# A change to a kernel

A Trainium2 kernel in raw Bass. Each change is traced through the code before it is run; then its result is given, and at the end why.

## The inputs

From the reference program:

~~~python
D_MODEL = 2048
BATCH = 1
SEQ = 256
DEPTH = 2
N_MIXERS = 2
POOL_WINDOWS = (2, 4, 8, 16)
N_POOL_GROUPS = 4
POOL_GROUP_DIM = D_MODEL // N_POOL_GROUPS
ATTN_PATTERNS = ((128, 1), (512, 4), (2048, 16))
N_ATTN_GROUPS = 3
HEAD_DIM = 128
N_SLOTS = 8
GROUP_WIDTH = N_SLOTS * HEAD_DIM
QKV_WIDTH = 3 * N_ATTN_GROUPS * GROUP_WIDTH
BLOCK = 128
N_TOTAL_HEADS = N_ATTN_GROUPS * N_SLOTS
D_FF = 4 * D_MODEL
LN_EPS = 1e-5
DEEPNORM_ALPHA = (2 * DEPTH) ** 0.25
DEEPNORM_BETA = (8 * DEPTH) ** -0.25
N_POOL_LAYERS = (DEPTH + 1) // 2
N_ATTN_LAYERS = DEPTH // 2
DEPTH_2 = 1
MIX_WIDTH = D_MODEL
SSM_WIDTH = MIX_WIDTH // 2
SSM_GROUP = 16
SSM_GROUPS = SSM_WIDTH // SSM_GROUP
SSM_STATE = 64
DT_MIN = 1e-3
DT_MAX = 1e-1
QK_NOPE_DIM = 128
QK_ROPE_DIM = 64
V_HEAD_DIM = 128
MLA_WIDTH = MIX_WIDTH - SSM_WIDTH
MLA_HEADS = MLA_WIDTH // V_HEAD_DIM
Q_LORA_RANK = D_MODEL // 4
KV_LORA_RANK = D_MODEL // 8
ROPE_THETA = 10000.0
Q_BLOCK = 128
CONV_WIDTH = 3
RMS_EPS = 1e-6
def setup_inputs(seed=0):
    out = dict(first_inputs(seed))
    for name, value in second_inputs(seed + 1).items():
        if name != "x":
            out[name + "_2"] = value
    return out
def setup_inputs(seed=0):
    import zlib
    import numpy as np
    out = dict(_drawn_inputs(seed))
    spreads = {}
    factors = {'attn_norm_w_2': 3.322,
     'ssm_lambda_re_2': 200.0,
     'ssm_lambda_im_2': 32.088,
     'ssm_log_dt_2': 35.856,
     'ssm_b_re_2': 44.576,
     'ssm_b_im_2': 45.088,
     'ssm_c_re_2': 44.448,
     'ssm_c_im_2': 44.68,
     'ssm_b_glu_2': 3.357}
    for name, (base, spread) in spreads.items():
        noise = np.random.default_rng([zlib.crc32(name.encode()), seed]).standard_normal(out[name].shape)
        drawn = base * np.exp(spread * noise) if base else spread * noise
        out[name] = __import__('jax').numpy.asarray(drawn.astype(out[name].dtype))
    for name, factor in factors.items():
        out[name] = (out[name] * factor).astype(out[name].dtype)
    return out
~~~

## The kernel

This version passes the check below. Parts that the changes do not touch are left out, as marked.

~~~python
from contextlib import ExitStack
import concourse.bass as bass
from concourse import mybir
F32 = mybir.dt.float32
F32R = mybir.dt.float32r
I32 = mybir.dt.int32
ALU = mybir.AluOpType
ACT = mybir.ActivationFunctionType
AX = mybir.AxisListType
P = 128
T = 256
D = 2048
# ... lines 13 to 69 left out
LO0, _l = {}, 0
for _name, _n in (("mix0", 4), ("mlp0", 4), ("mix1", 4), ("attn2", 4), ("q", 1), ("kv", 1), ("mla", 2), ("ffn2", 4)):
    LO0[_name] = _l
# ... lines 73 to 117 left out
def build(nc, x_t, x_rows, gain_rows, weights, ssm_compact, ssm_skip, features, consts, dist_table, ssm_lam, positions, out):
    with ExitStack() as ctx:
# ... lines 120 to 210 left out
        kv_tmp = at("kv_tmp", 18, [P, 2, T])
        y_mix = at("y_mix", 24, [P, 8, T])
        m_prob_buf = at("m_prob_buf", 58, [P, 384])
        m_turned_buf = at("m_turned_buf", 59.5, [P, 384])
        k_rope = at("k_rope", 61, [ROPE, T])
        rope_a = at("rope_a", 62, [ROPE, T])
        mla_out = at("mla_out", 50, [P, 8, T])
        gelu_tmp = at("gelu_tmp", 65, [P, 8, T])
        gelu_hi = at("gelu_hi", 73, [P, 8, T], F32R)
        gelu_lo = at("gelu_lo", 81, [P, 8, T], F32R)
        gate_out = at("gate_out", 32, [P, 8, T])
        ssm_tmp = at("ssm_tmp", 40, [P, 8, T])
        ssm_hi = at("ssm_hi", 65, [P, 8, T], F32R)
        ssm_lo = at("ssm_lo", 32, [P, 8, T], F32R)
        mla_tmp = at("mla_tmp", 40, [P, 8, T])
        mla_hi = at("mla_hi", 0, [P, 8, T], F32R)
        mla_lo = at("mla_lo", 8, [P, 8, T], F32R)
        ps = ctx.enter_context(nc.psum_tensor("ps", [P, 8, 512], F32))
        drive_dram = nc.dram_tensor("drive_tables", (PAIRS, P, 2 * P), F32, kind="Internal").ap()
        read_dram = nc.dram_tensor("read_tables", (PAIRS, P, 3 * P), F32, kind="Internal").ap()
        def half(bank, h):
            return ps[:, bank, h * T:(h + 1) * T]
        def block_ps(b):
            return ps[:, 2 * b:2 * b + 2, :].rearrange("p b (h t) -> p (b h) t", t=T)
        def wait_used(eng, q, s=SLOTS - 1):
            eng.wait_ge(chunk_used, q * SLOTS + (SLOTS + s + 1))
        def up_quad(q0, g, per):
            return q0 if isinstance(g, int) and g == 0 else g * per + (q0 - 1)
        def m_buf(slot, a, b):
            return m_io[:, slot % 2, a:b, :].rearrange("p a t -> p (a t)")
        def fcol(name, i):
            return feat[:, bass.ds(FEAT[name] + i, 1)]
        def ccol(name, a=0, n=None, rows=P):
            n = dict(CONSTS)[name] - a if n is None else n
            return const[0:rows, CONST[name] + a:CONST[name] + a + n]
        landed = [sem(f"landed{i}") for i in range(SLOTS)]
        hi_ready, lo_ready, chunk_used = sem("hi_ready"), sem("lo_ready"), sem("chunk_used")
        x_landed = [sem(f"x_landed{i}") for i in range(4)]
        table_landed, lam_landed, out_landed = sem("table_landed"), sem("lam_landed"), sem("out_landed")
        ones_ready = sem("ones_ready")
        x_hi_ready, x_lo_ready, resid_landed, resid_ready = sem("x_hi_ready"), sem("x_lo_ready"), sem("resid_landed"), sem("resid_ready")
        tail_done, tok_var, tok_std, tok_xc, tok_turned, tok_y, x_scaled, row_used = (
            sem(n) for n in ("tail_done", "tok_var", "tok_std", "tok_xc", "tok_turned", "tok_y", "x_scaled", "row_used"))
        rows_landed = {n: sem("rows_landed_" + n) for n in ("mix0", "mlp0", "mix1", "mlp1", "final")}
        rows_biased, rows_squared, first_rstd = sem("rows_biased"), sem("rows_squared"), sem("first_rstd")
        block_free = sem("block_free")
        down_free = sem("down_free")
        tile_summed = sem("tile_summed")
        hidden_ready, hidden_hi, hidden_lo = sem("hidden_ready"), sem("hidden_hi"), sem("hidden_lo")
        conv_start, conv_done, sig_ready = sem("conv_start"), sem("conv_done"), sem("sig_ready")
        pad_ready, summed, pooled, pooled_hi, pooled_lo = (sem(n) for n in ("pad_ready", "summed", "pooled", "pooled_hi", "pooled_lo"))
        y_hi, y_lo, powers_ready = sem("y_hi"), sem("y_lo"), sem("powers_ready")
        norm_sq, norm_var, norm_std, norm_y, norm_hi, norm_lo = (
            sem(n) for n in ("norm_sq", "norm_var", "norm_std", "norm_y", "norm_hi", "norm_lo"))
        qk_summed, v_ready = sem("qk_summed"), sem("v_ready")
        scores_done, shift_ready, exp_done, prob_ready = sem("scores_done"), sem("shift_ready"), sem("exp_done"), sem("prob_ready")
        turned, turned_copied, head_done, head_hi, head_lo = (sem(n) for n in ("turned", "turned_copied", "head_done", "head_hi", "head_lo"))
        compact_landed, skip_landed, job_ready, job_turned, job_lags, job_copied, lags_copied, inner_ready, tables_stored, inner_stored = (
            sem(n) for n in ("compact_landed", "skip_landed", "job_ready", "job_turned", "job_lags", "job_copied", "lags_copied",
                             "inner_ready", "tables_stored", "inner_stored"))
        drive_landed = [sem(f"drive_landed{i}") for i in range(3)]
        read_landed, fill_free = sem("read_landed"), sem("fill_free")
        angles_ready, trig_ready, table_ready = sem("angles_ready"), sem("trig_ready"), sem("table_ready")
        drive_done, state_copied, scan_done, scan_rest_done, y_done, y_ready = (
            sem(n) for n in ("drive_done", "state_copied", "scan_done", "scan_rest_done", "y_done", "y_ready"))
        ssm_sq, ssm_var, ssm_root, ssm_high, ssm_low, y_other = (sem(n) for n in ("ssm_sq", "ssm_var", "ssm_root", "ssm_high", "ssm_low", "y_other"))
        gelu_sq, gelu_arg, gelu_sig, gelu_ready, gelu_hi_ready, gelu_lo_ready, glu_sig, gated = (
            sem(n) for n in ("gelu_sq", "gelu_arg", "gelu_sig", "gelu_ready", "gelu_hi_ready", "gelu_lo_ready", "glu_sig", "gated"))
        m_q, m_q_copied, m_kv_copied, rope_done, rope_ready, m_score, m_shift, m_exp, m_prob, m_turned, m_pt, m_out, m_out_copied = (
            sem(n) for n in ("m_q", "m_q_copied", "m_kv_copied", "rope_done", "rope_ready", "m_score", "m_shift", "m_exp", "m_prob",
                             "m_turned", "m_pt", "m_out", "m_out_copied"))
        act_steps, dve_steps, pool_steps = sem("act_steps"), sem("dve_steps"), sem("pool_steps")
        source = {"q": [(block_free, 2 + BLOCK["proj"] + 3)], "kv": [(block_free, 2 + BLOCK["proj"] + 4)],
                  "mla": [(m_out_copied, 4 * p + 4) for p in range(2)]}
        def norm_tmp(name):
            return {"q": q_tmp, "kv": kv_tmp, "mla": mla_tmp}[name][:]
        def norm_ps(name):
            return half({"q": 0, "kv": 1, "mla": 4}[name], 0)
        def down_ps(nb):
# ... lines 290 to 296 stand in the diff
            return a[:, tt, 512 * nb:512 * nb + 512]
        block = ctx.enter_context(nc.Block())
        def scan_view(pairs):
            return state[:, :, pairs, ROUND:].rearrange("p r s (j b) -> p r s j b", b=8)
        def scan_hop(eng, step, tmp, pairs, n, prev, cur, level, m):
            a, b = (tmp[:, i, 0:2 * n * m].rearrange("p (r s b) -> p r s b", r=2, s=n) for i in range(2))
            re = hop[:, level, 0:1, pairs].unsqueeze(3).to_broadcast([P, 2, n, m])
            cross = hop[:, level, 1:3, pairs].unsqueeze(3).to_broadcast([P, 2, n, m])
            step(eng.tensor_tensor(a, prev, re, ALU.mult))
            step(eng.tensor_tensor(b, prev[:, ::-1], cross, ALU.mult))
            step.settle()
            step(eng.tensor_tensor(a, a, b, ALU.add))
            step.settle()
            step(eng.tensor_tensor(cur, cur, a, ALU.add))
            step.settle()
        def scan_steps(eng, step, tmp, first, n, j0, j1):
            pairs = slice(first, first + n)
            sv = scan_view(pairs)
            for j in range(j0, j1):
                scan_hop(eng, step, tmp, pairs, n, sv[:, :, :, j - 1], sv[:, :, :, j], 0, 8)
        def scan_levels(eng, step, tmp, first, n):
            pairs = slice(first, first + n)
            ends = scan_view(pairs)[:, :, :, ROUND - 1]
            for level in range(3):
                d = 1 << level
                scan_hop(eng, step, tmp, pairs, n, ends[:, :, :, 0:8 - d], ends[:, :, :, d:8], 1 + level, 8 - d)
        def scan_carry(eng, step, tmp, first, n):
            m, pairs = ROUND - 1, slice(first, first + n)
            sv, shape = scan_view(pairs), [P, n, m, m]
            fa, fb = (tmp[:, i, 0:n * m * m].rearrange("p (s j b) -> p s j b", j=m, b=m) for i in range(2))
            for r, (pa, pb, o) in enumerate(((pow_re, pow_im, ALU.subtract), (pow_im, pow_re, ALU.add))):
                tgt = sv[:, r, :, 0:m, 1:8]
                step(eng.tensor_tensor(fa, pa[:, pairs, 0:m].unsqueeze(3).to_broadcast(shape),
                                       sv[:, 0, :, m, 0:m].unsqueeze(2).to_broadcast(shape), ALU.mult))
                step(eng.tensor_tensor(fb, pb[:, pairs, 0:m].unsqueeze(3).to_broadcast(shape),
                                       sv[:, 1, :, m, 0:m].unsqueeze(2).to_broadcast(shape), ALU.mult))
                step.settle()
                step(eng.tensor_tensor(tgt, tgt, fa, ALU.add))
                step.settle()
                step(eng.tensor_tensor(tgt, tgt, fb, o))
                step.settle()
        def scan_shift(eng, step, first, n):
            pairs = slice(first, first + n)
            step(eng.memset(state[:, :, pairs, 0:1], 0.0))
            step(eng.tensor_copy(state[:, :, pairs, 1:8], state[:, :, pairs, 8 * ROUND:8 * ROUND + 7]))
            step.settle()
        def times(eng, step, tmp, re, nim, re0, nim0, f_re, f_im, f_nim):
            for out_, fa, fb in ((re, f_re, f_im), (nim, f_nim, f_re)):
                step(eng.tensor_tensor(out_, re0, fa, ALU.mult))
                step(eng.tensor_tensor(tmp, nim0, fb, ALU.mult))
                step.settle()
                step(eng.tensor_tensor(out_, out_, tmp, ALU.add))
                step.settle()
        def copy_y(op, hf, n, rest):
            a, k = n // 4, n % 4
            banks, tiles = (slice(4, 6), slice(0, 4)) if hf == 0 else (slice(6, 7), slice(4, 6)) if rest else (slice(7, 8), slice(6, 8))
            src = ps[32 * k:32 * k + 32, banks, :].rearrange("p n (c a x) -> p (n c) a x", c=2, a=4)[:, :, a].rearrange(
                "p c (j b) -> p c j b", j=ROUND)
            dst = y_mix[32 * a:32 * a + 32, tiles, :].rearrange("p c (b j k) -> p c k j b", j=ROUND, k=STEP)[:, :, k]
            return op(dst, src, *rest)
        @block.sync
        def _(sp):
            def load(q, s, width=CW):
                sp.wait_ge(lo_ready, q * SLOTS + (s + 1))
                sp.dma_start(raw[:, s, 0:width],
                             weights[bass.ds(q * SLOTS + s, 1), :, 0:width].rearrange("a p c -> p (a c)")).then_inc(landed[s], 16)
            xv = x_t.rearrange("(n p) t -> p n t", p=P)
            for p in range(4):
                sp.dma_start(x_in[:, 4 * p:4 * p + 4, :], xv[:, 4 * p:4 * p + 4, :]).then_inc(x_landed[p], 16)
            def load_quads(q0, q1, widths=(CW,) * 4):
                with sp.Fori(q0, q1) as q:
                    for s in range(SLOTS):
                        load(q, s, widths[s])
            def load_attn(i0, i1):
                for i in range(i0, i1):
                    for s in range(SLOTS):
                        load(QUAD["attn"] + i, s, ATTN_WIDTHS[i % 3][s])
            def load_row(name):
                sp.dma_start(row[name][:], gain_rows[ROWS[name]].partition_broadcast(P)).then_inc(rows_landed[name[:-2]], 16)
# ... lines 376 to 406 left out
            sp.wait_ge(norm_lo, LO0["attn2"] + 4)
# ... lines 408 to 420 left out
            sp.wait_ge(norm_lo, LO0["ffn2"] + 4)
# ... lines 422 to 431 left out
        def _(act):
# ... lines 433 to 446 left out
            def norm_squares(name, src):
                act.wait_ge(norm_lo, LO0[name])
# ... lines 449 to 453 left out
            def norm_root(name):
                k = NORM[name]
                act.wait_ge(norm_lo, LO0[name])
# ... lines 457 to 469 left out
            def x_piece(name, y, p):
                n = 4 * TURNED[name] + p + 1
                gain, g0, bias, b0 = GAIN[name]
                if LO0[name] + p >= 2:
                    act.wait_ge(norm_lo, LO0[name] + max(0, p - 1))
# ... lines 475 to 723 left out
            def y_copies(hf, n0, n1, last):
                act.wait_ge(y_done, hf + 1)
                for n in range(n0, n1):
                    ins = copy_y(act.activation, hf, n, (ACT.Copy,))
                if last:
                    ins.then_inc(y_ready, 1)
            hi_mixer(4, 8)
            copy_u(0)
            hi_mixer(8, 10)
            for i in range(4):
                copy_state(i)
            hi_mixer(10, 12)
            copy_u(1)
            hi_mixer(12, 14)
            for i in range(4, 8):
                copy_state(i)
            hi_mixer(14, 16)
            copy_in(2)
            hi_mixer(16, 18)
            wait_used(act, *PLACE["proj", 14])
            norm_squares_ahead("q", mix_in[:, 0:4, :])
            copy_in(3)
            norm_squares_ahead("kv", mix_in[:, 4:6, :])
            hi_mixer(18, 19)
            norm_root("q")
            y_copies(0, 0, 5, False)
            norm_high("q", cq_hi)
            norm_root("kv")
            y_copies(0, 5, 8, False)
            norm_high("kv", ckv_hi)
            y_copies(0, 8, 16, True)
            def copy_q(h):
                act.wait_ge(m_q, h + 1)
                act.activation(m_buf(h, 0, 2), ps[:, 0, :], ACT.Copy).then_inc(m_q_copied, 1)
            def copy_kv(h):
                wait_used(act, *PLACE["mla", h])
                act.activation(m_buf(h, 2, 4), ps[:, 1, :], ACT.Copy).then_inc(m_kv_copied, 1)
            def exps(h):
                act.wait_ge(m_shift, h + 1)
                act.activation(m_prob_buf[:, 0:128], m_prob_buf[:, 0:128], ACT.Exp, bias=m_max[:, 0:1], scale=MLA_SCALE,
                               accum_out=m_den[:, 0:1])
                act.activation(m_prob_buf[:, 128:384], m_prob_buf[:, 128:384], ACT.Exp, bias=m_max[:, 1:2], scale=MLA_SCALE,
                               accum_out=m_den[:, 1:2]).then_inc(m_exp, 1)
            def copy_turned_mla(h):
                act.wait_ge(m_turned, h + 1)
                act.activation(m_turned_buf[:, 0:384], ps[:, 3, 0:384], ACT.Copy).then_inc(m_pt, 1)
            def copy_out(h):
                act.wait_ge(m_out, h + 1)
                act.activation(mla_out[:, h, :], half(4, 0), ACT.Copy).then_inc(m_out_copied, 1)
            def gelu(hf):
                act.wait_ge(gelu_arg, hf + 1)
                t = gelu_tmp[:, 4 * hf:4 * hf + 4, :]
                act.activation(t, t, ACT.Sigmoid).then_inc(gelu_sig, 1)
            def gelu_high(hf):
                act.wait_ge(gelu_ready, hf + 1)
                act.activation(gelu_hi[:, 4 * hf:4 * hf + 4, :], y_mix[:, 4 * hf:4 * hf + 4, :], ACT.Copy).then_inc(gelu_hi_ready, 1)
            def glu_gate(i):
                n = FILL["glu", i]
                wait_used(act, *PLACE["glu", i])
                for j in range(2):
                    ins = act.activation(gate_out[:, 2 * i + j, :], half(6 + n % 2, j), ACT.Sigmoid, bias=fcol("ssm_b_glu_2", 2 * i + j))
                ins.then_inc(glu_sig, 1)
            def gelu_square(hf):
                act.wait_ge(y_ready, 1 + hf)
                if hf:
                    act.wait_ge(y_other, 1)
                act.activation(gelu_tmp[:, 4 * hf:4 * hf + 4, :], y_mix[:, 4 * hf:4 * hf + 4, :], ACT.Square).then_inc(gelu_sq, 1)
            def gated_high(i):
                act.wait_ge(gated, i + 1)
                for k in range(2 * i, 2 * i + 2):
                    ins = act.activation(ssm_hi[:, k, :], y_mix[:, k, :], ACT.Copy, scale=fcol("ssm_out_norm_w_2", k))
                ins.then_inc(ssm_high, 1)
            copy_q(0)
            gelu_square(0)
            copy_kv(0)
            y_copies(1, 0, 8, False)
            copy_q(1)
            y_copies(1, 8, 16, True)
# ... lines 802 to 811 stand in the diff
            hi_mixer(19, 20)
            for h in range(1, N_HEADS):
                exps(h)
                if h < N_HEADS - 1:
                    copy_kv(h + 1)
                if 2 <= h <= 5:
                    glu_gate(h - 2)
                copy_turned_mla(h)
                if h < N_HEADS - 2:
                    copy_q(h + 2)
                hi_mixer(2 * h + 18, 2 * h + 19)
                if h == 6:
                    act.wait_ge(ssm_var, 1)
                    act.activation(ssm_std[:], ps[:, 5, 0:2], ACT.Sqrt, scale=1.0 / (8 * P), bias=ccol("rms_eps")).then_inc(ssm_root, 1)
                copy_out(h)
                hi_mixer(2 * h + 19, 2 * h + 20)
                if 2 <= h <= 5:
                    gated_high(h - 2)
            norm_squares("mla", mla_out)
            hi_mixer(34, 35)
            norm_root("mla")
            norm_high("mla", mla_hi)
            hi_mixer(35, 43)
            tail("ffn2", "rms_eps", y_rms, QUAD["ffn"], none=True)
            q0, b0, h0, n = QUAD["ffn"], BLOCK["ffn"], HIDDEN["ffn"], FF2 // HID
            def conv_first(g, half_):
                act.wait_ge(tile_summed, g * 8 + (WIDE["ffn"] + 4 * half_ + 4))
                if not (isinstance(g, int) and g == 0):
                    act.wait_ge(hidden_ready, g + h0)
                for nt in range(4):
                    i = g * 4 + (half_ * (FF2 // P) + nt)
                    ins = act.activation(conv[:, 4 * half_ + nt, :], up_sum[:, half_, nt, :], ACT.Identity,
                                         scale=fcol("ffn_conv_w_2", i + 2 * (2 * FF2 // P)), bias=fcol("ffn_conv_b_2", i))
                ins.then_inc(conv_start, 1)
            def gate(g):
                act.wait_ge(conv_done, g * 2 + 1)
                act.activation(gate_sig[:], conv[:, 0:4, :], ACT.Sigmoid).then_inc(sig_ready, 1)
            def ffn_split(g, last=False):
                act.wait_ge(hidden_ready, g + (h0 + 1))
                if not last and not (isinstance(g, int) and g == 0):
                    wait_used(act, g * 3 + (q0 + 1))
                act.activation(end_hi[:] if last else hid_hi[:], hid[:], ACT.Copy).then_inc(hidden_hi, 1)
            def group(g, q, last=False):
                conv_first(g, 0)
                hi1(q, 0)
                gate(g)
                for s in range(1, SLOTS):
                    hi1(q, s)
                conv_first(g, 1)
                if last:
                    ffn_split(g, True)
                hi4(q + 1)
                if not last:
                    ffn_split(g)
            hi4(q0 + 1)
            group(0, q0 + 2)
            with act.Fori(0, n - 2) as g:
                group(g + 1, g * 3 + (q0 + 4))
                hi4(g * 3 + (q0 + 6))
            group(n - 1, q0 + 3 * n - 2, True)
            for tt in range(2):
                row_sqrt("final", tt, "rms_eps")
        @block.vector
        def _(dve):
            step = Steps(dve, dve_steps)
            def lo1(q, s, width=CW):
                dve.wait_ge(hi_ready, q * SLOTS + (s + 1))
                dve.tensor_tensor(wlo[:, s, 0:width], raw[:, s, 0:width], whi[:, s, 0:width].bitcast(F32),
                                  ALU.subtract).then_inc(lo_ready, 1)
            def lo4(q, widths=(CW,) * 4):
                for s in range(SLOTS):
                    lo1(q, s, widths[s])
            def lo4_add(q, q_down, widths=(CW,) * 4):
                for s in range(SLOTS):
                    add_down(q_down, s)
                    lo1(q, s, widths[s])
            def norm(name, gain, src, dst_hi, dst_lo):
                k = NORM[name]
# ... lines 890 to 895 left out
                def lo(p):
                    dve.wait_ge(norm_hi, LO0[name] + p + 1)
                    a = slice(p * w, p * w + w)
                    dve.tensor_tensor(dst_lo[:, a, :], y[:, a, :], dst_hi[:, a, :].bitcast(F32), ALU.subtract).then_inc(norm_lo, 1)
# ... lines 900 to 945 left out
            def x_low(name, y, p):
                dve.wait_ge(norm_hi, LO0[name] + p + 1)
                a = slice(4 * p, 4 * p + 4)
                dve.tensor_tensor(xlo[:, a, :], y[:, p % 2], xhi[:, a, :].bitcast(F32), ALU.subtract).then_inc(norm_lo, 1)
# ... lines 950 to 1305 left out
            def rope(n, dst):
# ... lines 1307 to 1311 left out
                dve.tensor_tensor(dst, dst, rope_a[:], ALU.add).then_inc(rope_ready, 1)
# ... lines 1313 to 1316 left out
                step(dve.tensor_tensor(m_prob_buf[:, 0:384], ps[:, 2, 0:384], ccol("causal"), ALU.add))
                step.settle()
                step(dve.tensor_reduce(m_max[:, 0:1], m_prob_buf[:, 0:128], AX.X, ALU.max))
                step(dve.tensor_reduce(m_max[:, 1:2], m_prob_buf[:, 128:384], AX.X, ALU.max))
                step.settle()
                dve.tensor_scalar(m_max[:], m_max[:], -MLA_SCALE, None, ALU.mult).then_inc(m_shift, 1)
            def softmax_out(h):
                dve.wait_ge(m_exp, h + 1)
                step(dve.reciprocal(m_den[:], m_den[:]))
                step.settle()
                dve.tensor_scalar(m_prob_buf[:, 0:128], m_prob_buf[:, 0:128], m_den[:, 0:1], None, ALU.mult)
                dve.tensor_scalar(m_prob_buf[:, 128:384], m_prob_buf[:, 128:384], m_den[:, 1:2], None, ALU.mult).then_inc(m_prob, 1)
            def gelu_in(hf):
                k = 2.0 * (2.0 / 3.141592653589793) ** 0.5
                t = gelu_tmp[:, 4 * hf:4 * hf + 4, :]
                dve.wait_ge(gelu_sq, hf + 1)
                step(dve.tensor_scalar(t, t, 0.044715 * k, k, ALU.mult, ALU.add))
                step.settle()
                dve.tensor_tensor(t, t, y_mix[:, 4 * hf:4 * hf + 4, :], ALU.mult).then_inc(gelu_arg, 1)
            def gelu_out(hf):
                u = y_mix[:, 4 * hf:4 * hf + 4, :]
                dve.wait_ge(gelu_sig, hf + 1)
                dve.tensor_tensor(u, u, gelu_tmp[:, 4 * hf:4 * hf + 4, :], ALU.mult).then_inc(gelu_ready, 1)
            def gelu_low(hf):
                u = y_mix[:, 4 * hf:4 * hf + 4, :]
                dve.wait_ge(gelu_hi_ready, hf + 1)
                dve.tensor_tensor(gelu_lo[:, 4 * hf:4 * hf + 4, :], u, gelu_hi[:, 4 * hf:4 * hf + 4, :].bitcast(F32),
                                  ALU.subtract).then_inc(gelu_lo_ready, 1)
            def gate_y(i):
                a = slice(2 * i, 2 * i + 2)
                dve.wait_ge(glu_sig, i + 1)
                dve.sem_inc(fill_free, 1)
                dve.tensor_tensor(y_mix[:, a, :], y_mix[:, a, :], gate_out[:, a, :], ALU.mult).then_inc(gated, 1)
            def gated_low(i):
                dve.wait_ge(ssm_high, i + 1)
                for k in range(2 * i, 2 * i + 2):
                    ins = dve.scalar_tensor_tensor(out=ssm_lo[:, k, :], in0=y_mix[:, k, :], scalar=fcol("ssm_out_norm_w_2", k),
                                                   in1=ssm_hi[:, k, :].bitcast(F32), op0=ALU.mult, op1=ALU.subtract)
                ins.then_inc(ssm_low, 1)
            def ssm_scale():
                dve.wait_ge(ssm_root, 1)
                step(dve.reciprocal(ssm_rstd[:], ssm_std[:]))
                step.settle()
            def add_ssm(nb):
                wait_used(dve, *PLACE["out_ssm", 2 * nb + 1])
                for tt in range(2):
                    r = row_block(resid, tt, nb)
                    ins = dve.scalar_tensor_tensor(out=r, in0=ps[:, fill_bank("out_ssm", nb) + tt, :], scalar=ssm_rstd[:, tt:tt + 1], in1=r,
                                                   op0=ALU.mult, op1=ALU.add)
                ins.then_inc(fill_free, 1)
            lo_mixer(4, 8)
            lo_mixer(8, 10)
            dve.wait_ge(powers_ready, 1)
            dve.wait_ge(state_copied, 3)
            steps_of(0, 1, 4)
            lo_mixer(10, 11)
            steps_of(0, 4, 7)
            lo_mixer(11, 12)
            steps_of(0, 7, 8)
            scan_levels(dve, step, scan_tmp, 0, SCAN_DVE)
            lo_mixer(12, 13)
            close_scan(0)
            lo_mixer(13, 14)
            dve.wait_ge(state_copied, 7)
            steps_of(1, 1, 3)
            lo_mixer(14, 15)
            steps_of(1, 3, 6)
            lo_mixer(15, 16)
            steps_of(1, 6, 8)
            lo_mixer(16, 17)
            scan_levels(dve, step, scan_tmp, 16, SCAN_DVE)
            close_scan(1)
            lo_mixer(17, 19)
            norm("q", "mla_q_norm_w_2", mix_in[:, 0:4, :], cq_hi, cq_lo)
            norm("kv", "mla_kv_norm_w_2", mix_in[:, 4:6, :], ckv_hi, ckv_lo)
            dve.wait_ge(trig_ready, 4)
            rope(0, k_rope[:])
            dve.wait_ge(y_done, 2)
            for n in range(16):
                ins = copy_y(dve.tensor_copy, 1, n, ())
            ins.then_inc(y_other, 1)
            rope_head(0)
            gelu_in(0)
            softmax_in(0)
            rope_head(1)
            softmax_out(0)
            gelu_in(1)
            for hf in range(2):
                gelu_out(hf)
            for hf in range(2):
                gelu_low(hf)
            lo_mixer(19, 20)
            for h in range(1, N_HEADS):
                softmax_in(h)
                if h < N_HEADS - 1:
                    rope_head(h + 1)
                softmax_out(h)
                if 2 <= h <= 5:
                    gate_y(h - 2)
                lo_mixer(2 * h + 18, 2 * h + 20)
                if 2 <= h <= 5:
                    gated_low(h - 2)
                if h == 6:
                    ssm_scale()
                    add_ssm(0)
            lo_mixer(34, 35)
            add_ssm(1)
            norm("mla", "mla_out_norm_w_2", mla_out, mla_hi, mla_lo)
            for nb in range(2, 4):
                lo_mixer(31 + 2 * nb, 33 + 2 * nb)
                add_ssm(nb)
            for nb in range(2):
                lo_mixer(39 + 2 * nb, 41 + 2 * nb)
                wait_used(dve, *PLACE["out_mla", 2 * nb + 1])
                n = FILL["out_mla", nb] + 1
                add_block(nb, fill_bank("out_mla", nb), fill_free, 1, n)
            last = [(nb, (b, b + 1), PLACE["out_mla", 2 * nb + 1], TAIL["out_mla"] + nb - 1)
                    for nb, b in ((2, fill_bank("out_mla", 2)), (3, fill_bank("out_mla", 3)))]
            tail("ffn2", last, fill_free, FILL["out_mla", 2], y_rms, QUAD["ffn"], lo_at=1, none=True)
            q0, h0, n = QUAD["ffn"], HIDDEN["ffn"], FF2 // HID
            def conv_rest(g, half_):
                dve.wait_ge(conv_start, g * 2 + (half_ + 1))
                for lag, tap in ((1, 1), (2, 0)):
                    for nt in range(4):
                        i = g * 4 + (half_ * (FF2 // P) + nt)
                        o = conv[:, 4 * half_ + nt, lag:T]
                        ins = dve.scalar_tensor_tensor(out=o, in0=up_sum[:, half_, nt, 0:T - lag],
                                                       scalar=fcol("ffn_conv_w_2", i + tap * (2 * FF2 // P)), in1=o,
                                                       op0=ALU.mult, op1=ALU.add)
                        if lag == 1:
                            step(ins)
                    if lag == 1:
                        step.settle()
                ins.then_inc(conv_done, 1)
                dve.wait_ge(conv_done, g * 2 + (half_ + 1))
            def group(g, q, q_up, adds, last=False):
                gate_sum, value_sum = up_sum[:, 0], up_sum[:, 1]
                conv_rest(g, 0)
                sum_tile(value_sum, q_up, 0, 0)
                lo1(q, 0)
                dve.wait_ge(sig_ready, g + 1)
                if not (isinstance(g, int) and g == 0):
                    dve.wait_ge(hidden_lo, g + h0)
                step(dve.tensor_tensor(hid[:], conv[:, 0:4, :], gate_sig[:], ALU.mult))
                for s in range(1, SLOTS):
                    sum_tile(value_sum, q_up, s, s)
                    lo1(q, s)
                conv_rest(g, 1)
                def value():
                    step.settle()
                    dve.tensor_tensor(hid[:], hid[:], conv[:, 4:8, :], ALU.mult).then_inc(hidden_ready, 1)
                def split(hi, lo):
                    dve.wait_ge(hidden_hi, g + (h0 + 1))
                    dve.tensor_tensor(lo[:], hid[:], hi[:].bitcast(F32), ALU.subtract).then_inc(hidden_lo, 1)
                if last:
                    value()
                for s in range(SLOTS):
                    if adds:
                        add_down(q, s)
                    else:
                        sum_tile(gate_sum, q, s, s)
                    lo1(q + 1, s)
# ... lines 1479 to 1608 left out
        def _(pe):
# ... lines 1610 to 1648 left out
            def wide_first(name, q, free):
                pe.wait_ge(block_free, free)
                banks = FIRST_BANKS[name]
                for p in range(4):
                    ks = range(4 * p, 4 * p + 4)
                    pe.wait_ge(norm_hi, LO0[name] + p + 1)
# ... lines 1655 to 1661 left out
                    pe.wait_ge(norm_lo, LO0[name] + p + 1)
# ... lines 1663 to 1712 left out
            def block_first(name, q, free):
                pe.wait_ge(block_free, free)
                b = TURNED_IN[name][0]
                for p in range(4):
                    ks = range(4 * p, 4 * p + 4)
                    pe.wait_ge(norm_hi, LO0[name] + p + 1)
# ... lines 1719 to 1725 left out
                    pe.wait_ge(norm_lo, LO0[name] + p + 1)
# ... lines 1727 to 1827 left out
            def v_part(h, j):
                q = QUAD["attn"] + 3 * h
                if h == 0:
                    pe.wait_ge(norm_hi, LO0["mlp0"] + j + 1)
# ... lines 1832 to 1842 left out
                if h == 0:
                    pe.wait_ge(norm_lo, LO0["mlp0"] + j + 1)
# ... lines 1845 to 1965 left out
                quad_tile(q, i // 4 % 2, i % 4, s, 1)
            block_first("attn2", QUAD["mixer"], n0 + 1)
            for i in range(4, 6):
                proj_tile(i)
            drive(0)
            drive(1)
            for i in range(6, 10):
                proj_tile(i)
            drive(2)
            drive(3)
            for i in range(10, 13):
                proj_tile(i)
            read_out(0)
            for i in range(13, 15):
                proj_tile(i)
            norm("q", mix_in)
            norm("kv", mix_in)
            rope(mix_in[:, 6, :], 3)
            read_out(1)
            def project_q(h):
                q, s = PLACE["mla", h]
                chunk(q, s)
                for j in range(2):
                    ins = tile(half(0, j), s, j * ROPE, 192, 4, cq_hi, cq_lo)
                ins.then_inc(m_q, 1)
            def project_kv(h):
                s = PLACE["mla", h][1]
                tile(half(1, 0), s, 768, 256, 2, ckv_hi, ckv_lo)
                for tt in range(2):
                    o = ps[:, 1, T + tt * HD:T + (tt + 1) * HD]
                    for k in range(2):
                        c, t = slice(768 + k * 256 + P, 768 + k * 256 + 256), slice(tt * P, tt * P + P)
                        pe.matmul(o, ckv_hi[:, k, t], whi[:, s, c], start=k == 0, stop=False)
                        pe.matmul(o, ckv_hi[:, k, t], wlo[:, s, c], start=False, stop=False)
                        ins = pe.matmul(o, ckv_lo[:, k, t], whi[:, s, c], start=False, stop=k == 1)
                ins.then_inc(chunk_used, 1)
            def rope_q(h):
                pe.wait_ge(m_q_copied, h + 1)
                rope(m_buf(h, 1, 2))
            def mla_scores(h):
                pe.wait_ge(m_kv_copied, h + 1)
                pe.wait_ge(rope_ready, h + 2)
                q, k, turned_q = m_buf(h, 0, 1), m_buf(h, 2, 3), m_buf(h, 4, 5)
                for qt in range(2):
                    o = ps[:, 2, 128 * qt:128 + 256 * qt]
                    t, keys = slice(qt * P, qt * P + P), slice(0, P + P * qt)
                    pe.matmul(o, q[:, t], k[:, keys], start=True, stop=False)
                    ins = pe.matmul(o, turned_q[0:ROPE, t], k_rope[:, keys], start=False, stop=True)
                ins.then_inc(m_score, 1)
            def mla_turn(h):
                pe.wait_ge(m_prob, h + 1)
                for b in range(3):
                    ins = pe.transpose(ps[:, 3, b * P:(b + 1) * P], m_prob_buf[:, b * P:(b + 1) * P], ccol("ident"))
                ins.then_inc(m_turned, 1)
            def mla_mix(h):
                pe.wait_ge(m_pt, h + 1)
                pt, v = m_turned_buf, m_buf(h, 3, 4)
                pe.matmul(ps[:, 4, 0:128], v[:, 0:HD], pt[:, 0:128], start=True, stop=True)
                pe.matmul(ps[:, 4, 128:256], v[:, 0:HD], pt[:, 128:256], start=True, stop=False)
                pe.matmul(ps[:, 4, 128:256], v[:, HD:2 * HD], pt[:, 256:384], start=False, stop=True).then_inc(m_out, 1)
            def fill_glu(i, j):
                n = FILL["glu", i]
                q, s = PLACE["glu", i]
                if j == 0:
                    if i == 0:
                        pe.wait_ge(y_ready, 2)
                        pe.wait_ge(y_other, 1)
                    if n >= 2:
                        pe.wait_ge(fill_free, n - 1)
                    chunk(q, s)
                ins = tile(half(6 + n % 2, j), s, j * P, 256, 8, gelu_hi, gelu_lo, (gelu_lo_ready, 0) if i + j == 0 else None)
                if j:
                    ins.then_inc(chunk_used, 1)
            def out_rows_tile(kind, i, tt):
                hi, lo = (ssm_hi, ssm_lo) if kind == "out_ssm" else (mla_hi, mla_lo)
                k0 = 4 * (i % 2)
                return rows_tile(ps[:, fill_bank(kind, i // 2) + tt, :], PLACE[kind, i][1], tt, range(k0, k0 + 4), hi, lo, i % 2 == 0, i % 2 == 1)
            def out_ready(kind, i):
# ... lines 2044 to 2050 stand in the diff
                    pe.wait_ge(norm_lo, LO0["mla"] + i + 1)
            def out_fill(kind, i, tt):
                if tt == 0:
                    out_ready(kind, i)
                ins = out_rows_tile(kind, i, tt)
                if tt:
                    ins.then_inc(chunk_used, 1)
            def fill(h, part):
                if 1 <= h <= 4:
                    fill_glu(h - 1, part)
                elif h >= 5:
                    out_fill("out_ssm", h - 5, part)
            def ssm_squares():
                pe.wait_ge(ssm_sq, 4)
                pe.wait_ge(rope_ready, N_HEADS + 1)
                for tt in range(2):
# ... lines 2067 to 2075 stand in the diff
            project_q(1)
            for h in range(N_HEADS):
                mla_scores(h)
                if h < N_HEADS - 1:
                    rope_q(h + 1)
                    project_kv(h + 1)
                if h < N_HEADS - 2:
                    project_q(h + 2)
                    mla_turn(h)
                    fill(h, 0)
                    mla_mix(h)
                    fill(h, 1)
                elif h == N_HEADS - 2:
                    fill(h, 0)
                    ssm_squares()
                    mla_turn(h)
                    fill(h, 1)
                    mla_mix(h)
                else:
                    fill(h, 0)
                    fill(h, 1)
                    mla_turn(h)
                    out_fill("out_ssm", 3, 0)
                    mla_mix(h)
            out_fill("out_ssm", 3, 1)
            out_fill("out_ssm", 4, 0)
            out_fill("out_ssm", 4, 1)
            norm("mla", mla_out)
            for i in range(5, 8):
                for tt in range(2):
                    out_fill("out_ssm", i, tt)
            for i in range(4):
                for tt in range(2):
                    out_fill("out_mla", i, tt)
            for tt in range(2):
                for i in range(4, 8):
                    if tt == 0:
                        out_ready("out_mla", i)
                    ins = out_rows_tile("out_mla", i, tt)
                    if tt:
                        ins.then_inc(chunk_used, 2 if i == 7 else 1)
                    elif i % 2:
                        ins.then_inc(tail_done, 1)
            turn_x("ffn2", xn, fill_free, FILL["out_mla", 2] + 4, 1)
            q0, b0, h0, n = QUAD["ffn"], BLOCK["ffn"], HIDDEN["ffn"], FF2 // HID
            w0 = WIDE["ffn"]
            def up(g, quad):
                for i in range(2):
                    wide_block(quad + i, g * 8 + (w0 + 4 * i - 3))
            wide_first("ffn2", q0, b0 + 1)
            wide_block(q0 + 1, w0 + 1)
            with pe.Fori(0, n - 1) as g:
                up(g + 1, g * 3 + (q0 + 2))
                down(g * 3 + (q0 + 4), g * 8 + UNITS["ffn"], g + (h0 + 1))
            down_last(q0 + 3 * n - 1, UNITS["ffn"] + 8 * (n - 1), h0 + n, end_hi, end_lo)
def shape_constants():
    import numpy as np
    t = np.zeros((P, N_CONST), np.float32)
    def put(name, a):
        t[:a.shape[0], CONST[name]:CONST[name] + a.shape[1]] = a
    put("ident", np.eye(P))
    far = 1e37
    dist = np.zeros((P, 3 * 384), np.float32)
    lag = np.arange(T)[:, None] - np.arange(T)[None, :]
    for g, (window, dil) in enumerate(((128, 1), (512, 4), (2048, 16))):
        ok = (lag >= 0) & (lag <= window) & (lag % dil == 0)
        d = np.where(ok, lag, far)
        dist[:, 384 * g:384 * g + 128] = d[:P, :P]
        dist[:, 384 * g + 128:384 * g + 384] = d[P:, :]
    c = np.where(lag >= 0, 0.0, -far)
    put("causal", np.concatenate([c[:P, :P], c[P:, :]], axis=1))
    n = N_GROUPS * N_HEADS
    put("slope", np.broadcast_to(-np.exp2(-8.0 * np.arange(1, n + 1) / n) / ATTN_SCALE, (P, n)))
    sel, rot, h = np.zeros((P, ROPE)), np.zeros((P, ROPE)), ROPE // 2
    for i in range(ROPE):
        sel[ROPE + i, i] = 1.0
    for i in range(h):
        rot[ROPE + h + i, i] = -1.0
        rot[ROPE + i, h + i] = 1.0
# ... lines 2155 to 2247 left out
~~~

## The check

Each version is built for the chip and then run in the instruction-level simulator with its race detector on. The run must end, and the outputs must be finite and agree with the reference within bounds. A version can fail by a data race, a semaphore race, a deadlock, NaN or inf, wrong values, a read of memory that it has not written, or a refusal by the build. The simulator fills memory that was never written with NaN and refuses most reads of bytes that still belong to an earlier tile.

## Change 1, to the kernel above

~~~diff
--- before.py
+++ after.py
@@ -290,7 +290,7 @@
             return ps[:, 4 + 2 * (nb % 2):6 + 2 * (nb % 2), :]
         def fill_bank(kind, nb):
             n = FILL[kind, nb]
-            return 2 if n >= 6 and n % 2 == 0 else 6
+            return 0 if n == 5 else 2 if n >= 6 and n % 2 == 0 else 6
         def rows_of(a, nb):
             return a[:, :, 512 * nb:512 * nb + 512]
         def row_block(a, tt, nb):
@@ -802,10 +802,10 @@
             exps(0)
             copy_kv(1)
             gelu_square(1)
+            copy_turned_mla(0)
+            copy_q(2)
             gelu(0)
-            copy_turned_mla(0)
             gelu(1)
-            copy_q(2)
             gelu_high(0)
             copy_out(0)
             gelu_high(1)
@@ -2044,7 +2044,7 @@
                 n = FILL[kind, i // 2]
                 chunk(*PLACE[kind, i])
                 if i % 2 == 0:
-                    pe.wait_ge(fill_free, n if n < 6 else n - 1)
+                    pe.wait_ge(fill_free, n if n < 5 else n - 1)
                 if i < 2 and kind == "out_ssm":
                     pe.wait_ge(ssm_low, 2 * i + 2)
                 elif i < 2:
@@ -2067,9 +2067,9 @@
                     for k in range(8):
                         ins = pe.matmul(ps[:, 5, tt:tt + 1], ssm_tmp[:, k, tt * P:tt * P + P], ones[:, 0:1], start=k == 0, stop=k == 7)
                 ins.then_inc(ssm_var, 1)
+            pe.wait_ge(norm_lo, LO0["q"] + 1)
+            project_q(0)
             pe.wait_ge(norm_lo, LO0["kv"] + 1)
-            pe.wait_ge(rope_ready, 1)
-            project_q(0)
             project_kv(0)
             pe.wait_ge(y_ready, 1)
             rope_q(0)
~~~

### Trace

1. Hunks in order.
 - `fill_bank`: fill 5 (`out_ssm`, nb=1) moves from banks 6,7 to banks 0,1.
 - ACT: `copy_turned_mla(0)` and `copy_q(2)` now stand before `gelu(0)`; they touch banks 3 and 0, `m_turned_buf` and `m_io` slot 0.
 - `out_ready`: fill 5 waits `fill_free` >= 4 instead of 5.
 - PE start: `project_q(0)` now waits only `norm_lo` >= LO0["q"]+1, the kv wait stands before `project_kv(0)`, and `rope_ready >= 1` is gone.

2. Fill numbers. `gate_y` raises `fill_free` to 1..4 and `add_ssm(0..3)` to 5..8. The glu wait `n - 1` and the old `n if n < 6` fit glu = 0..3, out_ssm = 4..7, out_mla = 8..11. The FILL table itself is left out. The banks become 4→6,7; 5→0,1; 6→2,3; 7→6,7; 8→2,3.

3. Is bank 0 or 1 still live when fill 5 starts? Its first write is `fill(7, 0)`, so out_ssm chunk 2. The last writer of bank 0 is `project_q(7)`, issued at h=5. `rope_q(7)` at h=6 waits `m_q_copied` >= 8, which closes bank 0. The last writer of bank 1 is `project_kv(7)` at h=6. `mla_scores(7)` waits `m_kv_copied` >= 8 just before `fill(7, 0)`, which closes bank 1. No later `copy_q` or `copy_kv` exists.

4. Is the weaker wait enough? Banks 0,1 do not hold fill 4, so `add_ssm(0)` may still read 6,7. Fill 6 waits 5 and its banks 2,3 are drained: `m_shift`, `m_exp`, `m_prob`, `m_turned` and `m_pt` stand ahead of `mla_mix(7)`. Fill 7 returns to 6,7 and waits 6, which comes after `add_ssm(0)`. DVE alone increments, in queue order, so no foreign increment meets a wait.

5. Who reads fill 5, and who overwrites it? `add_ssm(1)` calls `fill_bank("out_ssm", 1)`, so it follows the move, after `wait_used(dve, *PLACE["out_ssm", 3])`. Fill 8 waits `fill_free` >= 7, later than `add_ssm(1)`'s 6, so `turn_x` and `wide_first` find banks 0,1 drained. `norm("mla")` uses bank 4 and `ssm_squares` bank 5, so neither touches them.

6. ACT order: can `copy_turned_mla(0)` block something it needs? It needs `m_turned` 1, from `mla_turn(0)`, which needs `m_prob` 1. DVE reaches `softmax_out(0)` through `gelu_in(0)` (`gelu_sq` 1), `softmax_in(0)` and `rope_head(1)`. Those depend on `gelu_square(0)`, `copy_q(1)`, `copy_kv(0)` and `exps(0)`, all earlier on ACT. `gelu_in(1)` follows `softmax_out(0)`, and needs `gelu_square(1)`, also earlier. Nothing there awaits `gelu_sig`.

7. Does PE reach `mla_turn(0)`? `project_q(2)` stands before it and needs its chunk. The old `copy_turned_mla(0)` already preceded `hi_mixer(19, 20)`, and the lo parts through 18 precede `norm("q")` on DVE. Hence no new cycle. `copy_q(2)` overwrites head 0's q; `m_q` >= 3 is raised after `mla_scores(0)` on PE, and the tensor engine page of the Trainium skill says matmuls complete in program order.

8. Running PE ahead: `mla_scores(1)` rewrites bank 2 after `rope_ready` >= 3, which follows `softmax_in(0)` on DVE. `mla_mix(1)` needs `m_pt` 2, after `copy_out(0)` on ACT. The GELU buffers (65 and up) miss `m_turned_buf` (59.5 to 61). These hold.

9. PE start: are `cq_hi` and `cq_lo` ready? q has one piece, and `norm_lo` rises after waiting `norm_hi`; LO0 gives q=16, so 17 covers both. Bank 0 held `half(0, 0)` for the q norm; its root precedes `norm_high("q")` on ACT, and `norm_hi` precedes `norm_lo`. Bank 1 still belongs to the kv norm, and its wait now stands before `project_kv(0)`.

10. What did `rope_ready >= 1` guard? `rope(mix_in[:, 6, :], 3)` passes 3, read as the PSUM bank; its body is left out. Banks 4 to 7 hold y, and 0,1 the norms, which supports that reading. Later writers: bank 2 by `mla_scores(0)` after `rope_ready` >= 2, bank 3 by `mla_turn(0)` after `m_prob` 1, both later on DVE than `rope(0, k_rope[:])`. `rope_q(0)` goes to another bank (5, by `ssm_squares`' guard), after `y_ready` >= 1. `k_rope` is read only after `rope_ready` >= 2. The removed wait was covered.

11. Are proj blocks in banks 0,1 drained before the earlier `project_q(0)`? PE's `norm("kv")` stands before it, and `source` ties kv to `block_free` +4; the body of `norm` is left out.

12. No fault was found. The riskiest new access is fill 5 into banks 0,1, closed by `pe.wait_ge(m_kv_copied, h + 1)` at h=7 and `m_q_copied` 8 at h=6. A pass is expected; the unprinted `rope` body is the remaining doubt.

Verdict before the run: it passes the check (chance of passing: 89 in 100).

### Result

The version failed with a data race.

~~~text
RaceCondition: Single-core race (core 0)
WRITE(rope_a_111) without proper synchronization with prior op READ(rope_a_111) which is DVE instruction #1218, but this WRITE is only synchronized with DVE instructions through #1217.
Prior Instruction I-4088 : DVE TensorTensor wait:S[dve_steps]>=314 out=[dt.float32@k_rope_110_set:[[256, 64], [1, 256]]] in=[dt.float32@k_rope_110_set:[[256, 64], [1, 256]], dt.float32@rope_a_111_set:[[256, 64], [1, 256]]] op=AluOpType.add  update:S[rope_ready]++1
Current Instruction I-4107 : DVE TensorTensor wait:S[rope_done]>=2 out=[dt.float32@rope_a_111_set:[[256, 64], [1, 256]]] in=[dt.float32@ps_set+2560:[[4096, 64], [1, 256]], dt.float32@rope_cos_set:[[256, 64], [1, 256]]] op=AluOpType.mult  update:S[dve_steps]++1
~~~

## Trying a fix

The message sets two DVE instructions against each other. I-4088 is the closing add of `rope(0, k_rope[:])`: it reads `rope_a` and raises `rope_ready` to 1. I-4107 waits `rope_done` >= 2 and rewrites `rope_a` from `ps_set+2560`, bank 5 (2560/512), for head 0. Nothing makes DVE wait for its own add, #1218. Before the change the order ran through PE: `rope_ready` >= 1, then `rope_q(0)`, then `rope_done` 2. The deleted `pe.wait_ge(rope_ready, 1)` cut it. Step 10 weighed PSUM banks and `k_rope`, but not `rope_a`. The repair must put that wait ahead of `rope_q(0)`; placed there, it leaves `project_q(0)` and `project_kv(0)` early. Later calls need nothing: `rope_q(h + 1)` follows `mla_scores(h)`, which waits `rope_ready` >= h+2.

~~~diff
--- before.py
+++ after.py
@@ -2073,4 +2073,5 @@
             project_kv(0)
             pe.wait_ge(y_ready, 1)
+            pe.wait_ge(rope_ready, 1)
             rope_q(0)
             project_q(1)
~~~

The matmuls that raise `rope_done` to 2 now follow `rope_ready` 1, so I-4107 follows I-4088. No cycle is expected: `rope(0, k_rope[:])` stood behind the same PE wait before the change and needs neither early projection. Increment 2 of `rope_ready` comes after this wait. The remaining risk is a hidden fault in the parts not yet reached, chiefly fill 5 in banks 0,1; recounting its waits found none. Chance of passing: 90 in 100.

The patched version passed the check.

The pass confirms that PE's `rope_ready` >= 1, taken just before `rope_q(0)`, orders the two uses of `rope_a`; no chip ran it. That `rope_q(0)` raises `rope_done` to 2 rests on a left-out body, though the try states it flatly. The patch cures the fault, keeps both projections early, and gives up only the overlap of `rope_q(0)`, and of what PE issues after it, with the end of `rope(0, k_rope[:])`. The try has one order the wrong way round: before the change the PE wait stood behind `rope(0, k_rope[:])`, whose closing add raises `rope_ready`, and not the add behind the wait. The try's "must" is too strong: a DVE wait for `rope_ready` >= 1 before `rope_head(0)` would order the two uses as well.

## Why change 1 failed

Program order on DVE does not order a read by one instruction before a later instruction's write: the writer needs a wait that covers the read or an explicit drain, here PE's round trip before the change. The rule is the race message's. On a chip harm is unlikely: the Trainium skill's PSUM page calls VectorE's queue strict FIFO, and 16 `copy_y` ops stand between. This write-after-read was not run there.

The trace in hindsight. Step 10 went wrong in its last sentence, "The removed wait was covered." It never asked which DVE instruction later relied on that wait through PE and `rope_done`. Step 12's expectation of a pass rested on that sentence and was wrong with it.

The printed code shows the need: one buffer serves every call (`rope_a = at("rope_a", 62, [ROPE, T])`), and the closing add increments `rope_ready` rather than passing through `step`. Between `rope(0, k_rope[:])` and `rope_head(0)` no printed DVE line waits on `rope_ready`. `dve.wait_ge(y_done, 2)` likely comes from PE's `read_out(1)` (its body is unprinted), which stands before the removed wait in the old order too, so it never carried this order.

Step 10's placing of head ropes in bank 5 was right. Step 12's riskiest access, fill 5, was not the fault; the moved banks also stand in the patched version, as does the new ACT order.

To carry over. When a change deletes a cross-engine wait, follow it back to the engine that raised the semaphore: a reused scratch buffer there may have had its earlier read ordered before its next write only through that round trip.
